# A change to a kernel

A Trainium2 kernel in Tile for eight cores. Each change is traced through the code before it is run; then its result is given, and at the end why.

## The inputs

From the reference program:

~~~python
D_MODEL = 2048
BATCH = 1
SEQ = 256
DEPTH = 1
N_META = 16
BLOCK = 128
PAD = BLOCK - N_META
ATT_WIDTH = D_MODEL // 2
ATT_HEAD_DIM = 64
ATT_Q_HEADS = ATT_WIDTH // ATT_HEAD_DIM
ATT_KV_HEADS = 2
ATT_GROUP = ATT_Q_HEADS // ATT_KV_HEADS
ATT_KV_WIDTH = ATT_KV_HEADS * ATT_HEAD_DIM
WINDOW = 128
ROPE_THETA = 10000.0
RET_WIDTH = D_MODEL - ATT_WIDTH
RET_HEAD_DIM = 256
RET_HEADS = RET_WIDTH // RET_HEAD_DIM
MIX_WIDTH = ATT_WIDTH + RET_WIDTH
SPLITS = [ATT_WIDTH,
          ATT_WIDTH + ATT_KV_WIDTH,
          ATT_WIDTH + 2 * ATT_KV_WIDTH,
          ATT_WIDTH + 2 * ATT_KV_WIDTH + RET_WIDTH,
          ATT_WIDTH + 2 * ATT_KV_WIDTH + 2 * RET_WIDTH,
          ATT_WIDTH + 2 * ATT_KV_WIDTH + 3 * RET_WIDTH]
IN_COLS = ATT_WIDTH + 2 * ATT_KV_WIDTH + 4 * RET_WIDTH
PEER_HEADS = 8
PEER_N_KEYS = 128
PEER_N_EXPERTS = PEER_N_KEYS * PEER_N_KEYS
PEER_D_KEY = 256
PEER_HALF = PEER_D_KEY // 2
PEER_TOPK = 16
PEER_TOKEN_BLOCK = 128
LN_EPS = 1e-5
def setup_float32(seed: int = 0) -> dict:
    key = jax.random.key(0)
    ks = jax.random.split(key, 16)
    nrm = lambda k, shape: jax.random.normal(k, shape, jnp.float32)
    x = nrm(ks[0], (BATCH, SEQ, D_MODEL))
    meta_tokens = nrm(ks[1], (N_META, D_MODEL))
    ln_in_g = 1.0 + 0.02 * nrm(ks[2], (D_MODEL,))
    ln_in_b = 0.02 * nrm(ks[3], (D_MODEL,))
    beta = DEEPNORM_BETA
    col_scale = jnp.concatenate([
        jnp.ones((ATT_WIDTH + ATT_KV_WIDTH,), jnp.float32),
        jnp.full((ATT_KV_WIDTH,), beta, jnp.float32),
        jnp.ones((2 * RET_WIDTH,), jnp.float32),
        jnp.full((RET_WIDTH,), beta, jnp.float32),
        jnp.ones((RET_WIDTH,), jnp.float32)])
    w_in = nrm(ks[4], (DEPTH, D_MODEL, IN_COLS)) * (D_MODEL ** -0.5) * col_scale
    att_sinks = 0.5 * nrm(ks[5], (DEPTH, ATT_Q_HEADS))
    w_out = nrm(ks[6], (DEPTH, MIX_WIDTH, D_MODEL)) * (MIX_WIDTH ** -0.5) * beta
    ln_mix_g = 1.0 + 0.02 * nrm(ks[7], (DEPTH, D_MODEL))
    ln_mix_b = 0.02 * nrm(ks[8], (DEPTH, D_MODEL))
    peer_wq = nrm(ks[9], (DEPTH, D_MODEL, PEER_HEADS * PEER_D_KEY)) * (D_MODEL ** -0.5)
    peer_subkeys = nrm(ks[10], (DEPTH, PEER_HEADS, 2, PEER_N_KEYS, PEER_HALF)) * (PEER_HALF ** -0.5)
    peer_u = nrm(ks[11], (DEPTH, PEER_N_EXPERTS, D_MODEL)) * (D_MODEL ** -0.5)
    peer_v = nrm(ks[12], (DEPTH, PEER_N_EXPERTS, D_MODEL)) * beta
    ln_ffn_g = 1.0 + 0.02 * nrm(ks[13], (DEPTH, D_MODEL))
    ln_ffn_b = 0.02 * nrm(ks[14], (DEPTH, D_MODEL))
    return {"x": x, "meta_tokens": meta_tokens, "ln_in_g": ln_in_g, "ln_in_b": ln_in_b,
            "w_in": w_in, "att_sinks": att_sinks, "w_out": w_out,
            "ln_mix_g": ln_mix_g, "ln_mix_b": ln_mix_b,
            "peer_wq": peer_wq, "peer_subkeys": peer_subkeys, "peer_u": peer_u, "peer_v": peer_v,
            "ln_ffn_g": ln_ffn_g, "ln_ffn_b": ln_ffn_b}
def setup_float32(seed=0):
    import zlib
    import numpy as np
    out = dict(_drawn_inputs(seed))
    spreads = {}
    factors = {'att_sinks': 8.0, 'ln_ffn_g': 2.779, 'ln_ffn_b': 2.788}
    for name, (base, spread) in spreads.items():
        noise = np.random.default_rng([zlib.crc32(name.encode()), seed]).standard_normal(out[name].shape)
        drawn = base * np.exp(spread * noise) if base else spread * noise
        out[name] = __import__('jax').numpy.asarray(drawn.astype(out[name].dtype))
    for name, factor in factors.items():
        out[name] = (out[name] * factor).astype(out[name].dtype)
    return out
def setup_inputs():
    return {k: jnp.asarray(v).astype(jnp.bfloat16) for k, v in setup_float32(0).items()}
~~~

## The kernel

This version passes the check below. Lines that stand in the diff are not repeated here, as marked.

~~~python
import ml_dtypes
import numpy as np
import concourse.bass as bass
import concourse.tile as tile
from concourse import mybir
BF = mybir.dt.bfloat16
F32 = mybir.dt.float32
U32 = mybir.dt.uint32
A = mybir.AluOpType
AF = mybir.ActivationFunctionType
AX = mybir.AxisListType
GROUPS = [list(range(8))]
ALL = ("core_a", "core_b", "hbm")
ALPHA = 2.0 ** 0.25
EPS = 1e-5
def input_shard_spec():
    return {
        "att_sinks": (None, ALL),
        "peer_wq": (None, None, ALL),
        "peer_subkeys": (None, ALL, None, None, None),
        "peer_u": (None, ALL, None),
        "peer_v": (None, ALL, None),
    }
def _tables():
    bf = ml_dtypes.bfloat16
    ident = np.eye(128, dtype=np.float32)
    sel = np.zeros((128, 8, 128), np.float32)
    for j in range(2):
        for q in range(4):
            for r in range(8):
                for i in range(16):
                    sel[r * 16 + i, j * 4 + q, q * 32 + j * 16 + i] = 1.0
    perm = np.zeros((128, 128), np.float32)
    for h in range(2):
        for d in range(32):
            perm[64 * h + d + 32, 64 * h + d] = -1.0
            perm[64 * h + d, 64 * h + d + 32] = 1.0
    quarter = np.zeros((128, 128), np.float32)
    for q in range(4):
        quarter[q, 32 * q:32 * q + 32] = 1.0
    q = np.arange(128)
    mask = np.full((128, 400), -1e30, np.float32)
    qp, kp = q[:, None] + 16, np.arange(144)[None, :]
    d = qp - kp
    mask[:, :144][(d >= 0) & (d < 128)] = 0.0
# ... lines 46 to 52 stand in the diff
        return (inv[rows][:, None] * pos[None, :]).astype(np.float32)
    aa = angles(64, np.arange(128) % 32)
    ar = angles(256, np.arange(128))
    blk = np.zeros((128, 128), np.float32)
    for p in range(128):
        blk[p, p % 32::32] = 0.25
    cf = np.concatenate([np.cos(aa), np.sin(aa), np.cos(ar), np.sin(ar), blk], 1).astype(np.float32)
    dec = np.zeros((4, 128, 640), np.float32)
    for h in range(4):
        g = 1.0 - 2.0 ** (-5.0 - h)
        for col, (k0, kn, q0, qn) in zip((0, 256, 512), ((0, 16, 16, 256), (16, 128, 16, 256), (144, 128, 144, 128))):
            rel = (q0 + np.arange(qn))[None, :] - (k0 + np.arange(kn))[:, None]
            dec[h, :kn, col:col + qn] = np.where(rel >= 0, np.exp(np.maximum(rel, 0) * np.log(g)), 0.0) / 16.0
    pc = np.zeros((8, 128, 4), np.float32)
    for c in range(8):
        pc[c, :, 0] = 16.0 * c
# ... lines 69 to 78 stand in the diff
    pc_d = nc.inline_tensor(pc_np, name="ccore")
    x = ins["x"][0]
    w_in, w_out, wq = ins["w_in"][0], ins["w_out"][0], ins["peer_wq"][0]
    sk = ins["peer_subkeys"][0, 0]
    u, v = ins["peer_u"][0], ins["peer_v"][0]
    out = outs[0][0]
    dma = nc.sync.dma_start
    def vec(k):
        return ins[k][0] if len(ins[k].shape) == 2 else ins[k][:]
    p0_cm = tc.sbuf_pool(name="p0", bufs=1)
    p0 = p0_cm.__enter__()
    stage_cm = tc.tile_pool(name="stage", bufs=4, side="right")
# ... lines 91 to 119 stand in the diff
    wrq = early.tile([128, 16, 256], BF, name="wrq")
# ... lines 121 to 154 stand in the diff
        rs = p0.tile([128, 1], F32, name=f"rs_{name}")
        nc.gpsimd.tensor_tensor(rs[:n, :], ve[:n, :], neghalf[:n, :], A.pow)
        return rs
    gbc = p0.tile([128, 2, 16], F32, name="gbc")
    hT = early.tile([128, 16, 272], BF, name="hT")
    def normalise(t, n, name):
        st = early.tile([128, 4, 6], F32, name=f"st_{name}")
        for k in range(4):
            nc.vector.bn_stats(st[:n, k, :], t[:, 512 * k:512 * k + 512])
        mv = early.tile([128, 2], F32, name=f"mv_{name}")
# ... lines 165 to 187 stand in the diff
        for c in range(16):
            nc.tensor.matmul(ps[:, :n], lhsT=w_ap(c), rhs=hT[:, c, c0:], start=c == 0, stop=c == 15)
        raw = early.tile([128, 272], BF, name=f"raw_{name}")
        nc.scalar.copy(raw[:, :n], ps[:, :n])
        rot = mm([128, 272])
        nc.tensor.matmul(rot[:, :n], lhsT=perm, rhs=raw[:, :n], start=True, stop=True)
        a = early.tile([128, 272], F32, name="ra", tag="ra")
        b = early.tile([128, 272], F32, name="rb", tag="rb")
        nc.vector.tensor_tensor(a[:, :n], ps[:, :n], cosa[:, c0:], A.mult)
        nc.vector.tensor_tensor(b[:, :n], rot[:, :n], sina[:, c0:], A.mult)
# ... lines 198 to 247 stand in the diff
        nc.tensor.matmul(sc[:, 0:144], lhsT=qT[hs, 0:128], rhs=kT[hs, 0:144], start=True, stop=True)
        nc.tensor.matmul(sc[:, 144:400], lhsT=qT[hs, 128:256], rhs=kT[hs, 16:272], start=True, stop=True)
        ss = early.tile([128, 400], F32, name=f"ss{h}")
        nc.vector.scalar_tensor_tensor(ss[:], sc[:], 0.125, mask, A.mult, A.add)
        p = early.tile([128, 400], BF, name=f"p{h}")
        sm = early.tile([128, 12], F32, name=f"sm{h}")
        for j, (a, b) in enumerate(((0, 144), (144, 400))):
            nc.vector.reduce_max(sm[:, j:j + 1], ss[:, a:b], axis=AX.X)
        nc.vector.tensor_scalar(sm[:, 2:4], sm[:, 0:2], sinkf[:, h:h + 1], -1.0, A.max, A.mult)
        for j, (a, b) in enumerate(((0, 144), (144, 400))):
            nc.scalar.activation(p[:, a:b], ss[:, a:b], AF.Exp, bias=sm[:, 2 + j:3 + j], accum_out=sm[:, 4 + j:5 + j])
            nc.scalar.activation(sm[:, 6 + j:7 + j], sinkf[:, h:h + 1], AF.Exp, bias=sm[:, 2 + j:3 + j])
        nc.vector.tensor_tensor(sm[:, 8:10], sm[:, 4:6], sm[:, 6:8], A.add)
# ... lines 261 to 266 stand in the diff
            nc.tensor.transpose(pt[:, 1 + k, :], p[:, 16 + 128 * k:144 + 128 * k], ident)
# ... lines 268 to 287 stand in the diff
        if j:
            pieces.append((vn[2][:, 0:256], at[:, 512:640]))
        for k, (vv, aa) in enumerate(pieces):
            nc.tensor.matmul(ps[:], lhsT=aa, rhs=vv, start=k == 0, stop=k == len(pieces) - 1)
        st = early.tile([128, 6], F32, name=f"gst{j}")
        mv = early.tile([128, 2], F32, name=f"gmv{j}")
        nc.vector.bn_stats(st[:], ps[:])
        nc.vector.bn_aggr(mv[:], st[:])
        rs = rsqrt_eps(mv[:, 1:2], 128, f"gn{j}")
# ... lines 297 to 334 stand in the diff
                inc = cc.remote_dma_broadcast_einops(recv[j][:], part[j][:], remote_sem=sem, rearrange="R (S p) f -> S (R p) f")
                cc.wait_inc(sem, inc, acquire=[recv[j][:]])
    def fold(recv):
        ps = mm([128, 512])
        for j in range(2):
# ... lines 340 to 370 stand in the diff
    h1t = [late.tile([128, 16, 32], BF, name=f"h1t{k}", tag=f"ht{k}") for k in range(2)]
    h1g = [late.tile([128, 8, 16, 32], BF, name=f"h1g{k}", tag="h1hi" if k == 0 else "aT") for k in range(2)]
    for k in range(2):
# ... lines 374 to 414 stand in the diff
        nc.tensor.transpose(ps[:, k, :], skr[:, k, :], ident)
    nc.vector.tensor_copy(skT[:], ps[:])
    qh = late.tile([128, 2, 256], BF, name="qh", tag="ht0")
    ql = late.tile([128, 2, 256], BF, name="ql", tag="ht1")
    qps = [mm([128, 256]) for _ in range(2)]
# ... lines 420 to 426 stand in the diff
    iota16 = late.tile([128, 16], F32, name="iota16")
    nc.gpsimd.iota(iota16[:], pattern=[[1, 16]], base=0, channel_multiplier=0, allow_small_or_imprecise_dtypes=True)
    iota_i2 = late.tile([128, 128, 16], BF, name="iota_i2")
    nc.gpsimd.iota(iota_i2[:], pattern=[[1, 128], [0, 16]], base=0, channel_multiplier=0, allow_small_or_imprecise_dtypes=True)
    iota_m = p0.tile([128, 16, 128], BF, name="iota_m", tag="part0")
    nc.gpsimd.iota(iota_m[:], pattern=[[1, 16], [0, 128]], base=0, channel_multiplier=0, allow_small_or_imprecise_dtypes=True)
    routes = []
    for j in range(2):
        js = slice(128 * j, 128 * j + 128)
        sps = mm([128, 2, 128])
        for p in range(2):
            for k, qq in enumerate((qh, ql)):
                nc.tensor.matmul(sps[:, p, :], lhsT=qq[:, p, js], rhs=skT[:, p, :], start=k == 0, stop=k == 1)
        s0 = late.tile([128, 2, 128], F32, name="s0", tag="s0")
        nc.vector.tensor_copy(s0[:], sps[:])
        s1 = late.tile([128, 2, 128], F32, name="s1", tag="scr")
        tv = late.tile([128, 2, 16], F32, name="tv", tag="tv")
        ti = late.tile([128, 2, 16], U32, name="ti", tag="ti")
        for p in range(2):
            nc.vector.max(tv[:, p, 0:8], s0[:, p, :])
            nc.vector.match_replace(s1[:, p, :], tv[:, p, 0:8], s0[:, p, :], -3.0e38)
            nc.vector.max(tv[:, p, 8:16], s1[:, p, :])
            nc.vector.max_index(ti[:, p, 0:8], tv[:, p, 0:8], s0[:, p, :])
            nc.vector.max_index(ti[:, p, 8:16], tv[:, p, 8:16], s1[:, p, :])
        tif = late.tile([128, 2, 16], F32, name="tif", tag="tif")
        nc.vector.tensor_copy(tif[:], ti[:])
        cand = late.tile([128, 16, 16], F32, name="cand", tag="cand")
        nc.vector.tensor_tensor(cand[:], tv[:, 0, :].unsqueeze(2).to_broadcast([128, 16, 16]), tv[:, 1, :].unsqueeze(1).to_broadcast([128, 16, 16]), A.add)
        cf2 = cand[:].rearrange("p a b -> p (a b)")
        cand1 = late.tile([128, 256], F32, name="cand1", tag="scr")
        fv = late.tile([128, 16], F32, name="fv", tag="fv")
        fi = late.tile([128, 16], U32, name="fi", tag="fi")
# ... lines 459 to 464 stand in the diff
        nc.vector.tensor_single_scalar(ab[:, 0, :], fi[:], 4, A.logical_shift_right)
        nc.vector.tensor_single_scalar(ab[:, 1, :], fi[:], 15, A.bitwise_and)
        abf = late.tile([128, 2, 16], F32, name="abf", tag="abf")
        nc.vector.tensor_copy(abf[:], ab[:])
        pkt = late.tile([128, 3, 16], BF, name="pkt", tag="pkt")
        idf = late.tile([128, 2, 16], F32, name="idf", tag="idf")
        for p in range(2):
            oh = late.tile([128, 16, 16], F32, name="oh", tag="scr")
            nc.vector.tensor_tensor(oh[:], abf[:, p, :].unsqueeze(2).to_broadcast([128, 16, 16]), iota16[:].unsqueeze(1).to_broadcast([128, 16, 16]), A.is_equal)
# ... lines 474 to 483 stand in the diff
        for k in range(3):
            nc.tensor.transpose(tp[:, k, :], pkt[:, k, :], ident)
        rsend = late.tile([16, 384], BF, name=f"rsend{j}")
        nc.vector.tensor_copy(rsend[:], tp[:].rearrange("p a b -> p (a b)"))
        rt = late.tile([128, 384], BF, name=f"rt_{j}")
        with tc.collective(replica_groups=GROUPS, shared_outs=[rt[:]], sems=1) as cc:
            (sem,) = cc.sems
            inc = cc.remote_dma_broadcast_einops(rt[:], rsend[:], remote_sem=sem, repeat="R p f -> S (R p) f")
# ... lines 492 to 534 stand in the diff
        inc = cc.remote_dma_broadcast_einops(every[:], yb[:], remote_sem=sem, repeat="R p f -> S p R f")
# ... lines 536 to 540 stand in the diff
~~~

## The check

Each version is built for the chip and then run in the instruction-level simulator with its race detector on. The run must end, and the outputs must be finite and agree with the reference within bounds. A version can fail by a data race, a semaphore race, a deadlock, NaN or inf, wrong values, a read of memory that it has not written, or a refusal by the build. The simulator fills memory that was never written with NaN and refuses most reads of bytes that still belong to an earlier tile. Tile gives a tile its slot at its first write; tiles of one tag take their slots in the order in which the code first writes them, while other ready work may be reordered; a deadlock over slots is found when the kernel is built. The race detector takes semaphore waits and drains, with what follows from them, as order. Queue order serves between TensorE's matmuls and transposes, except in the row-tile case below; on another engine it does not order a compute instruction's write after an earlier compute instruction's read, whatever the distance. It also counts as data races, when nothing orders them, two engines on one PSUM bank and 32-partition quadrant, reads included; two matmuls from different row tiles of one tiling mode into one bank and quadrant; and two Pool instructions in which different Q7 cores both read or both write the same 16 partitions, the cores being counted from each operand's start partition. A wait on an engine's compute instruction covers its earlier compute instructions. Most reads of SBUF or PSUM bytes last written under another tensor's name are refused, padding included.

## Change 1, to the kernel above

~~~diff
--- before.py
+++ after.py
@@ -46,7 +46,7 @@
     qp, kp = q[:, None] + 144, np.arange(256)[None, :] + 16
     d = qp - kp
     mask[:, 144:][(d >= 0) & (d < 128)] = 0.0
-    cb = np.concatenate([ident, sel.reshape(128, 1024), perm, quarter, mask], 1).astype(bf)
+    cb = np.concatenate([perm, quarter, mask, sel.reshape(128, 1024)], 1).astype(bf)
     pos = np.arange(272, dtype=np.float32)
     def angles(dh, rows):
         inv = (10000.0 ** (-np.arange(0, dh, 2, dtype=np.float32) / np.float32(dh))).astype(np.float32)
@@ -69,10 +69,11 @@
         pc[c, :, 1] = 1.0 - c % 2
         pc[c, :, 2] = c % 2
         pc[c, :, 3] = -0.5
-    return cb, cf, dec, pc
+    return ident.astype(bf), cb, cf, dec, pc
 def kernel(tc, ins, outs):
     nc = tc.nc
-    cb_np, cf_np, dec_np, pc_np = _tables()
+    id_np, cb_np, cf_np, dec_np, pc_np = _tables()
+    id_d = nc.inline_tensor(id_np, name="cid")
     cb_d = nc.inline_tensor(cb_np, name="cbf")
     cf_d = nc.inline_tensor(cf_np, name="cfp")
     dec_d = nc.inline_tensor(dec_np, name="cdec")
@@ -91,29 +92,41 @@
     stage = stage_cm.__enter__()
     tr_cm = tc.psum_pool(name="ptr", bufs=2)
     ptr = tr_cm.__enter__()
-    mm_cm = tc.psum_pool(name="pmm", bufs=6)
+    mm_cm = tc.psum_pool(name="pmm", bufs=4)
     pmm = mm_cm.__enter__()
+    putr_cm = tc.psum_pool(name="putr", bufs=2)
+    putr = putr_cm.__enter__()
     early_cm = tc.sbuf_pool(name="early", bufs=1)
     early = early_cm.__enter__()
     def mm(shape, dtype=F32):
         return pmm.tile(shape, dtype, name="mm", tag="mm")
-    def tr(shape):
-        return ptr.tile(shape, BF, name="tr", tag="tr")
-    xt = [p0.tile([128, 2048], BF, name=f"x{k}", tag=f"ut{15 - k}") for k in range(2)]
-    xm = p0.tile([16, 2048], BF, name="xm", tag="ut13")
-    dma(out=xt[0][:], in_=x[0:128, :])
-    cb = p0.tile([128, cb_np.shape[1]], BF, name="cb")
-    dma(out=cb[:], in_=cb_d[:, :])
+    def tr(shape, dtype=BF):
+        return ptr.tile(shape, dtype, name="tr", tag="tr")
+    def wide(name, tag):
+        return p0.tile([128, 2048], BF, name=name, tag=tag)
+    pid = nc.sync.partition_id()
+    hd, kv = pid // 2, pid // 4
+    wr = w_in.rearrange("(c p) n -> p c n", p=128)
+    order = tc.manual_schedule(engines={mybir.EngineType.SP})
+    order.__enter__()
+    xt = [wide(f"x{k}", f"recv{k}") for k in range(2)]
+    xm = p0.tile([16, 2048], BF, name="xm", tag="wqB")
+    for h in range(2):
+        dma(out=xt[0][:, 1024 * h:1024 * h + 1024], in_=x[0:128, 1024 * h:1024 * h + 1024])
+    dma(out=xm[:], in_=ins["meta_tokens"][:, :])
+    ident_t = p0.tile([128, 128], BF, name="ident")
+    dma(out=ident_t[:], in_=id_d[:, :])
+    for h in range(2):
+        dma(out=xt[1][:, 1024 * h:1024 * h + 1024], in_=x[128:256, 1024 * h:1024 * h + 1024])
     gbrow = p0.tile([16, 2, 128], BF, name="gbrow")
     dma(out=gbrow[:, 0, :], in_=ins["ln_in_g"].rearrange("(c p) -> c p", p=128))
     dma(out=gbrow[:, 1, :], in_=ins["ln_in_b"].rearrange("(c p) -> c p", p=128))
-    dma(out=xt[1][:], in_=x[128:256, :])
-    dma(out=xm[:], in_=ins["meta_tokens"][:, :])
-    ident, perm, quarter, mask = cb[:, 0:128], cb[:, 1152:1280], cb[:, 1280:1408], cb[:, 1408:1808]
-    sel = cb[:, 128:1152].rearrange("p (a b) -> p a b", a=8)
-    pid = nc.sync.partition_id()
-    hd, kv = pid // 2, pid // 4
-    wr = w_in.rearrange("(c p) n -> p c n", p=128)
+    un = []
+    def load_u(m):
+        t = stage.tile([128, 2048], BF, name="un")
+        dma(out=t[:], in_=u[128 * m:128 * m + 128, :])
+        un.append(t)
+    load_u(0)
     wak = early.tile([128, 16, 64], BF, name="wak")
     waq = early.tile([128, 16, 128], BF, name="waq")
     wrk = early.tile([128, 16, 256], BF, name="wrk")
@@ -121,34 +134,45 @@
     wnat = early.tile([128, 16, 448], BF, name="wnat")
     dma(out=wak[:], in_=wr[:, :, bass.ds(kv * 64 + 1024, 64)])
     dma(out=waq[:], in_=wr[:, :, bass.ds(pid * 128, 128)])
+    load_u(1)
+    cb = p0.tile([128, cb_np.shape[1]], BF, name="cb")
+    dma(out=cb[:, 0:656], in_=cb_d[:, 0:656])
     cf = p0.tile([128, cf_np.shape[1]], F32, name="cf")
     dma(out=cf[:], in_=cf_d[:, :])
+    dma(out=wrk[:], in_=wr[:, :, bass.ds(hd * 256 + 2304, 256)])
     pc = p0.tile([128, 4], F32, name="pc")
     dma(out=pc[:], in_=pc_d[bass.ds(pid, 1), :, :].rearrange("a p f -> (a p) f"))
-    dma(out=wrk[:], in_=wr[:, :, bass.ds(hd * 256 + 2304, 256)])
+    sink = p0.tile([128, 2], BF, name="sink")
+    dma(out=sink[:], in_=ins["att_sinks"][:, :].to_broadcast([128, 2]))
     dma(out=wrq[:], in_=wr[:, :, bass.ds(hd * 256 + 1280, 256)])
-    dec = early.tile([128, 640], F32, name="dec")
-    dma(out=dec[:], in_=dec_d[bass.ds(hd, 1), :, :].rearrange("a p f -> (a p) f"))
+    load_u(2)
     dma(out=wnat[:, :, 256:320], in_=wr[:, :, bass.ds(kv * 64 + 1152, 64)])
     dma(out=wnat[:, :, 0:256], in_=wr[:, :, bass.ds(hd * 256 + 3328, 256)])
     dma(out=wnat[:, :, 320:448], in_=wr[:, :, bass.ds(pid * 128 + 4352, 128)])
-    sink = p0.tile([128, 2], BF, name="sink")
-    dma(out=sink[:], in_=ins["att_sinks"][:, :].to_broadcast([128, 2]))
+    dec = early.tile([128, 640], F32, name="dec")
+    dma(out=dec[:], in_=dec_d[bass.ds(hd, 1), :, :].rearrange("a p f -> (a p) f"))
+    load_u(3)
+    wo = [early.tile([128, 2048], BF, name=f"wo{k}") for k in range(2)]
+    dma(out=wo[0][:], in_=w_out[bass.ds(pid * 128, 128), :])
+    dma(out=wo[1][:], in_=w_out[bass.ds(pid * 128 + 1024, 128), :])
+    dma(out=cb[:, 656:1680], in_=cb_d[:, 656:1680])
     xo = early.tile([128, 512], BF, name="xo")
     for q in range(4):
         dma(out=xo[32 * q:32 * q + 32, :], in_=x[bass.ds(pid * 32, 32), 512 * q:512 * q + 512])
-    gv = early.tile([4, 6, 512], BF, name="gv")
+    gv = [p0.tile([4, 3, 512], BF, name=f"gv{k}", tag=f"part{k}") for k in range(2)]
     for n, k in enumerate(("ln_in_g", "ln_in_b", "ln_mix_g", "ln_mix_b", "ln_ffn_g", "ln_ffn_b")):
-        dma(out=gv[:, n, :], in_=vec(k).rearrange("(q f) -> q f", q=4))
-    wo = [p0.tile([128, 2048], BF, name=f"wo{k}", tag=f"ut{11 + k}") for k in range(2)]
-    dma(out=wo[0][:], in_=w_out[bass.ds(pid * 128, 128), :])
-    dma(out=wo[1][:], in_=w_out[bass.ds(pid * 128 + 1024, 128), :])
+        dma(out=gv[n // 3][:, n % 3, :], in_=vec(k).rearrange("(q f) -> q f", q=4))
     skr = p0.tile([128, 2, 128], BF, name="skr")
     dma(out=skr[:], in_=sk.rearrange("a n c -> n a c"))
+    ident = ident_t[:]
+    perm, quarter, mask = cb[:, 0:128], cb[:, 128:256], cb[:, 256:656]
+    sel = cb[:, 656:1680].rearrange("p (a b) -> p a b", a=8)
     cosa, sina, cosr, sinr = (cf[:, 272 * k:272 * k + 272] for k in range(4))
     blk = cf[:, 1088:1216]
     neghalf = p0.tile([128, 1], F32, name="neghalf")
     nc.vector.memset(neghalf[:], -0.5)
+    ebase = p0.tile([128, 16], F32, name="ebase")
+    nc.vector.memset(ebase[:], float(np.exp(np.float64(1.0))))
     def rsqrt_eps(var_ap, n, name):
         ve = p0.tile([128, 1], F32, name=f"ve_{name}")
         nc.vector.tensor_scalar(ve[:n, :], var_ap, EPS, None, A.add)
@@ -165,23 +189,55 @@
         nc.vector.bn_aggr(mv[:n, :], st[:n, :, :])
         rs = rsqrt_eps(mv[:n, 1:2], n, name)
         nc.vector.tensor_scalar(t[:], t[:], mv[:n, 0:1], rs[:n, :], A.subtract, A.mult)
+    def normalise_act(t, n, name):
+        junk = p0.tile([16, 2048], BF, name="junk", tag="gb")
+        mv = early.tile([128, 8], F32, name=f"mv_{name}")
+        nc.scalar.activation(junk[:n, :], t[:], AF.Square, accum_out=mv[:n, 0:1])
+        nc.scalar.activation(junk[:n, :], t[:], AF.Identity, accum_out=mv[:n, 1:2])
+        nc.gpsimd.tensor_scalar(mv[:n, 2:4], mv[:n, 0:2], 1.0 / 2048, None, A.mult)
+        nc.gpsimd.tensor_tensor(mv[:n, 4:5], mv[:n, 3:4], mv[:n, 3:4], A.mult)
+        nc.gpsimd.tensor_tensor(mv[:n, 5:6], mv[:n, 2:3], mv[:n, 4:5], A.subtract)
+        nc.gpsimd.tensor_scalar(mv[:n, 5:6], mv[:n, 5:6], EPS, None, A.add)
+        nc.gpsimd.tensor_tensor(mv[:n, 6:7], mv[:n, 5:6], neghalf[:n, :], A.pow)
+        nc.gpsimd.tensor_tensor(mv[:n, 7:8], mv[:n, 3:4], mv[:n, 6:7], A.mult)
+        nc.gpsimd.tensor_scalar(mv[:n, 7:8], mv[:n, 7:8], -1.0, None, A.mult)
+        nc.scalar.activation(t[:], t[:], AF.Identity, bias=mv[:n, 7:8], scale=mv[:n, 6:7])
+    uT = []
+    evac = [0]
+    def transpose_u(m):
+        ut = p0.tile([128, 16, 128], BF, name="ut", tag=f"ut{m}")
+        uT.append(ut)
+        for b in range(2):
+            ps = putr.tile([128, 8, 128], BF, name="ups")
+            for c in range(8):
+                s = 1024 * b + 128 * c
+                nc.tensor.transpose(ps[:, c, :], un[m][:, s:s + 128], ident)
+            if evac[0] % 3 == 2:
+                nc.vector.tensor_copy(ut[:, 8 * b:8 * b + 8, :], ps[:])
+            else:
+                nc.scalar.copy(ut[:, 8 * b:8 * b + 8, :], ps[:])
+            evac[0] += 1
+        if m + 4 < 16:
+            load_u(m + 4)
     normalise(xt[0], 128, "x0")
-    g_ps = tr([128, 2, 16])
+    normalise_act(xm, 16, "xm")
+    normalise(xt[1], 128, "x1")
+    hps = [mm([128, 3, 272], BF) for _ in range(4)] + [tr([128, 3, 272]), tr([128, 1, 272])]
+    for c in range(16):
+        nc.tensor.transpose(hps[c // 3][:, c % 3, 16:144], xt[0][:, 128 * c:128 * c + 128], ident)
+    for c in range(16):
+        nc.tensor.transpose(hps[c // 3][:, c % 3, 0:16], xm[:, 128 * c:128 * c + 128], ident[:16, :16])
+    g_ps = putr.tile([128, 2, 16], BF, name="ups")
     for k in range(2):
         nc.tensor.transpose(g_ps[:, k, :], gbrow[:, k, :], ident[:16, :16])
     nc.vector.tensor_copy(gbc[:], g_ps[:])
-    normalise(xm, 16, "xm")
-    normalise(xt[1], 128, "x1")
     for c in range(16):
-        ps = tr([128, 272])
-        s = slice(128 * c, 128 * c + 128)
-        nc.tensor.transpose(ps[:, 0:16], xm[:, s], ident[:16, :16])
-        nc.tensor.transpose(ps[:, 16:144], xt[0][:, s], ident)
-        nc.tensor.transpose(ps[:, 144:272], xt[1][:, s], ident)
+        nc.tensor.transpose(hps[c // 3][:, c % 3, 144:272], xt[1][:, 128 * c:128 * c + 128], ident)
+        ps = hps[c // 3][:, c % 3, :]
         if c % 2:
-            nc.scalar.activation(hT[:, c, :], ps[:], AF.Identity, bias=gbc[:, 1, c:c + 1], scale=gbc[:, 0, c:c + 1])
+            nc.scalar.activation(hT[:, c, :], ps, AF.Identity, bias=gbc[:, 1, c:c + 1], scale=gbc[:, 0, c:c + 1])
         else:
-            nc.vector.tensor_scalar(hT[:, c, :], ps[:], gbc[:, 0, c:c + 1], gbc[:, 1, c:c + 1], A.mult, A.add)
+            nc.vector.tensor_scalar(hT[:, c, :], ps, gbc[:, 0, c:c + 1], gbc[:, 1, c:c + 1], A.mult, A.add)
     def rope_att(w_ap, c0, name):
         n = 272 - c0
         ps = mm([128, 272])
@@ -198,50 +254,15 @@
         r = early.tile([128, 272], BF, name=f"rope_{name}")
         nc.vector.tensor_tensor(r[:, :n], a[:, :n], b[:, :n], A.add)
         return r
-    ak2 = p0.tile([128, 16, 128], BF, name="ak2", tag="ut10")
+    ak2 = p0.tile([128, 16, 128], BF, name="ak2", tag="wqA")
     for k in range(2):
         nc.gpsimd.tensor_copy(ak2[:, :, 64 * k:64 * k + 64], wak[:])
+    transpose_u(0)
     kT = rope_att(lambda c: ak2[:, c, :], 0, "k")
     qT = rope_att(lambda c: waq[:, c, :], 16, "q")
-    def rope_ret(w, c0, name):
-        n = 272 - c0
-        p1, p2 = mm([128, 272]), mm([128, 272])
-        for e, ps in enumerate((p1, p2)):
-            for c in range(16):
-                nc.tensor.matmul(ps[:, :n], lhsT=w[:, c, 128 * e:128 * e + 128], rhs=hT[:, c, c0:], start=c == 0, stop=c == 15)
-        t = [early.tile([128, 272], F32, name=f"rt{k}", tag=f"rt{k}") for k in range(4)]
-        nc.vector.tensor_tensor(t[0][:, :n], p1[:, :n], cosr[:, c0:], A.mult)
-        nc.vector.tensor_tensor(t[1][:, :n], p2[:, :n], sinr[:, c0:], A.mult)
-        nc.vector.tensor_tensor(t[2][:, :n], p2[:, :n], cosr[:, c0:], A.mult)
-        nc.vector.tensor_tensor(t[3][:, :n], p1[:, :n], sinr[:, c0:], A.mult)
-        r = early.tile([128, 2, 272], BF, name=f"rret_{name}")
-        nc.vector.tensor_tensor(r[:, 0, :n], t[0][:, :n], t[1][:, :n], A.subtract)
-        nc.vector.tensor_tensor(r[:, 1, :n], t[2][:, :n], t[3][:, :n], A.add)
-        return r
-    rk = rope_ret(wrk, 0, "k")
-    rq = rope_ret(wrq, 16, "q")
-    spans = ((0, 16), (16, 128), (144, 128))
-    vn = []
-    gate = []
-    for k, (t0, n) in enumerate(spans):
-        ps = mm([128, 448])
-        cols = 320 if k == 0 else 448
-        for c in range(16):
-            nc.tensor.matmul(ps[:n, :cols], lhsT=hT[:, c, t0:t0 + n], rhs=wnat[:, c, :cols], start=c == 0, stop=c == 15)
-        vt = early.tile([128, 320], BF, name=f"vn{k}")
-        nc.scalar.copy(vt[:n, :], ps[:n, 0:320])
-        vn.append(vt)
-        if k:
-            th = early.tile([128, 128], F32, name=f"th{k}")
-            nc.scalar.activation(th[:], ps[:, 320:448], AF.Tanh, scale=0.5)
-            nc.vector.tensor_scalar(th[:], th[:], 0.5, 0.5, A.mult, A.add)
-            gt = early.tile([128, 128], F32, name=f"gt{k}")
-            nc.vector.tensor_tensor(gt[:], ps[:, 320:448], th[:], A.mult)
-            gate.append(gt)
     sinkf = p0.tile([128, 2], F32, name="sinkf")
     nc.vector.tensor_copy(sinkf[:], sink[:])
-    mixT = early.tile([128, 2, 256], BF, name="mixT")
-    o_att = mm([128, 256])
+    probs = []
     for h in range(2):
         hs = slice(64 * h, 64 * h + 64)
         sc = mm([128, 400])
@@ -261,6 +282,63 @@
         nc.vector.reciprocal(sm[:, 10:12], sm[:, 8:10])
         for j, (a, b) in enumerate(((0, 144), (144, 400))):
             nc.vector.tensor_scalar(p[:, a:b], p[:, a:b], sm[:, 10 + j:11 + j], None, A.mult)
+        probs.append(p)
+    def rope_ret(w, c0, name):
+        n = 272 - c0
+        p1, p2 = mm([128, 272]), mm([128, 272])
+        for e, ps in enumerate((p1, p2)):
+            for c in range(16):
+                nc.tensor.matmul(ps[:, :n], lhsT=w[:, c, 128 * e:128 * e + 128], rhs=hT[:, c, c0:], start=c == 0, stop=c == 15)
+        t = [early.tile([128, 272], F32, name=f"rt{k}", tag=f"rt{k}") for k in range(4)]
+        nc.vector.tensor_tensor(t[0][:, :n], p1[:, :n], cosr[:, c0:], A.mult)
+        nc.vector.tensor_tensor(t[3][:, :n], p1[:, :n], sinr[:, c0:], A.mult)
+        nc.vector.tensor_tensor(t[1][:, :n], p2[:, :n], sinr[:, c0:], A.mult)
+        nc.vector.tensor_tensor(t[2][:, :n], p2[:, :n], cosr[:, c0:], A.mult)
+        r = early.tile([128, 2, 272], BF, name=f"rret_{name}")
+        nc.vector.tensor_tensor(r[:, 0, :n], t[0][:, :n], t[1][:, :n], A.subtract)
+        nc.vector.tensor_tensor(r[:, 1, :n], t[2][:, :n], t[3][:, :n], A.add)
+        return r
+    rk = rope_ret(wrk, 0, "k")
+    transpose_u(1)
+    rq = rope_ret(wrq, 16, "q")
+    spans = ((0, 16), (16, 128), (144, 128))
+    at = early.tile([128, 640], BF, name="at")
+    for (t0, n), (c0, q0, qn) in zip(spans, ((0, 0, 256), (256, 0, 256), (512, 128, 128))):
+        ps = mm([128, 256])
+        for e in range(2):
+            nc.tensor.matmul(ps[:n, :qn], lhsT=rk[:, e, t0:t0 + n], rhs=rq[:, e, q0:q0 + qn], start=e == 0, stop=e == 1)
+        nc.vector.tensor_tensor(at[:n, c0:c0 + qn], ps[:n, :qn], dec[:n, c0:c0 + qn], A.mult)
+    transpose_u(2)
+    vn = []
+    gate = [None]
+    for k, (t0, n) in enumerate(spans):
+        ps = mm([128, 448])
+        cols = 320 if k == 0 else 448
+        for c in range(16):
+            nc.tensor.matmul(ps[:n, :cols], lhsT=hT[:, c, t0:t0 + n], rhs=wnat[:, c, :cols], start=c == 0, stop=c == 15)
+        vt = early.tile([128, 320], BF, name=f"vn{k}")
+        nc.scalar.copy(vt[:n, :], ps[:n, 0:320])
+        vn.append(vt)
+        if k:
+            th = early.tile([128, 128], F32, name=f"th{k}")
+            nc.scalar.activation(th[:], ps[:, 320:448], AF.Tanh, scale=0.5)
+            nc.vector.tensor_scalar(th[:], th[:], 0.5, 0.5, A.mult, A.add)
+            gt = early.tile([128, 128], F32, name=f"gt{k}")
+            nc.vector.tensor_tensor(gt[:], ps[:, 320:448], th[:], A.mult)
+            gate.append(gt)
+    transpose_u(3)
+    wq_r = wq.rearrange("(c p) n -> p c n", p=128)
+    wqs = [p0.tile([128, 8, 256], BF, name=f"wqs{k}", tag=f"wq{'AB'[k]}") for k in range(2)]
+    for k in range(2):
+        dma(out=wqs[k][:], in_=wq_r[:, 8 * k:8 * k + 8, :])
+    transpose_u(4)
+    mixT = early.tile([128, 2, 2, 8, 16], BF, name="mixT")
+    def by_tile(ap):
+        return ap.rearrange("p (s j i) -> p j s i", s=8, j=2)
+    o_att = mm([128, 256])
+    for h in range(2):
+        hs = slice(64 * h, 64 * h + 64)
+        p = probs[h]
         pt = tr([128, 4, 128])
         nc.tensor.transpose(pt[:16, 0, :], p[:, 0:16], ident)
         for k in range(3):
@@ -268,20 +346,16 @@
         ptm = early.tile([16, 128], BF, name=f"ptm{h}")
         pts = early.tile([128, 3, 128], BF, name=f"pts{h}")
         nc.vector.tensor_copy(ptm[:], pt[:16, 0, :])
-        nc.scalar.copy(pts[:], pt[:, 1:4, :])
+        nc.vector.tensor_copy(pts[:], pt[:, 1:4, :])
         vs = slice(256, 320)
         nc.tensor.matmul(o_att[hs, 0:128], lhsT=vn[0][:16, vs], rhs=ptm[:], start=True, stop=False)
         nc.tensor.matmul(o_att[hs, 0:128], lhsT=vn[1][:, vs], rhs=pts[:, 0, :], start=False, stop=True)
         nc.tensor.matmul(o_att[hs, 128:256], lhsT=vn[1][:, vs], rhs=pts[:, 1, :], start=True, stop=False)
         nc.tensor.matmul(o_att[hs, 128:256], lhsT=vn[2][:, vs], rhs=pts[:, 2, :], start=False, stop=True)
-    nc.vector.tensor_copy(mixT[:, 0, :], o_att[:])
-    at = early.tile([128, 640], BF, name="at")
-    for (t0, n), (c0, q0, qn) in zip(spans, ((0, 0, 256), (256, 0, 256), (512, 128, 128))):
-        ps = mm([128, 256])
-        for e in range(2):
-            nc.tensor.matmul(ps[:n, :qn], lhsT=rk[:, e, t0:t0 + n], rhs=rq[:, e, q0:q0 + qn], start=e == 0, stop=e == 1)
-        nc.vector.tensor_tensor(at[:n, c0:c0 + qn], ps[:n, :qn], dec[:n, c0:c0 + qn], A.mult)
-    rT = tr([128, 2, 128])
+    nc.vector.tensor_copy(mixT[:, 0, :, :, :], by_tile(o_att[:]))
+    transpose_u(5)
+    transpose_u(6)
+    rT = tr([128, 256])
     for j in range(2):
         ps = mm([128, 256])
         pieces = [(vn[0][:16, 0:256], at[:16, 128 * j:128 * j + 128]), (vn[1][:, 0:256], at[:, 256 + 128 * j:384 + 128 * j])]
@@ -297,38 +371,34 @@
         o1 = early.tile([128, 128], F32, name=f"o1_{j}")
         nc.vector.tensor_scalar(o1[:], ps[:, 0:128], pc[:, 1:2], None, A.mult)
         nc.vector.scalar_tensor_tensor(o1[:], ps[:, 128:256], pc[:, 2:3], o1[:], A.mult, A.add)
-        nc.vector.tensor_scalar(o1[:], o1[:], mv[:, 0:1], rs[:], A.subtract, A.mult)
+        nc.vector.scalar_tensor_tensor(o1[:], o1[:], mv[:, 0:1], gate[1 + j][:], A.subtract, A.mult)
         ob = early.tile([128, 128], BF, name=f"ob_{j}")
-        nc.vector.tensor_tensor(ob[:], o1[:], gate[j][:], A.mult)
-        nc.tensor.transpose(rT[:, j, :], ob[:], ident)
-    nc.vector.tensor_copy(mixT[:, 1, :], rT[:].rearrange("p a b -> p (a b)"))
-    h_own = early.tile([128, 512], F32, name="h_own")
-    gb = p0.tile([128, 6, 512], BF, name="gb")
-    for n in range(6):
-        ps = mm([128, 512])
-        nc.tensor.matmul(ps[:], lhsT=quarter[:4, :], rhs=gv[:, n, :], start=True, stop=True)
-        nc.scalar.copy(gb[:, n, :], ps[:])
-    def ln_own(src, dst, n, name):
+        nc.vector.tensor_scalar(ob[:], o1[:], rs[:], None, A.mult)
+        nc.tensor.transpose(rT[:, 128 * j:128 * j + 128], ob[:], ident)
+    nc.vector.tensor_copy(mixT[:, 1, :, :, :], by_tile(rT[:]))
+    gb = p0.tile([128, 6, 512], BF, name="gb", tag="gb")
+    def load_gb(rows):
+        for n in rows:
+            ps = mm([128, 512])
+            nc.tensor.matmul(ps[:], lhsT=quarter[:4, :], rhs=gv[n // 3][:, n % 3, :], start=True, stop=True)
+            nc.scalar.copy(gb[:, n, :], ps[:])
+    def ln_own(src, tmp, dst, n, name):
         st = p0.tile([128, 6], F32, name=f"ost_{name}")
-        mv = p0.tile([128, 4], F32, name=f"omv_{name}")
+        mv = p0.tile([128, 2], F32, name=f"omv_{name}")
         nc.vector.bn_stats(st[:], src[:])
-        nc.vector.bn_aggr(mv[:, 0:2], st[:])
-        nc.vector.tensor_tensor(mv[:, 2:3], mv[:, 0:1], mv[:, 0:1], A.mult)
-        nc.vector.tensor_tensor(mv[:, 1:2], mv[:, 1:2], mv[:, 2:3], A.add)
+        nc.vector.bn_aggr(mv[:], st[:])
+        nc.vector.scalar_tensor_tensor(mv[:, 1:2], mv[:, 0:1], mv[:, 0:1], mv[:, 1:2], A.mult, A.add)
         ps = mm([128, 2])
-        nc.tensor.matmul(ps[:], lhsT=blk, rhs=mv[:, 0:2], start=True, stop=True)
+        nc.tensor.matmul(ps[:], lhsT=blk, rhs=mv[:], start=True, stop=True)
         m2 = p0.tile([128, 4], F32, name=f"om2_{name}")
         nc.vector.tensor_copy(m2[:, 0:2], ps[:])
-        nc.vector.tensor_tensor(m2[:, 2:3], m2[:, 0:1], m2[:, 0:1], A.mult)
-        nc.vector.tensor_tensor(m2[:, 3:4], m2[:, 1:2], m2[:, 2:3], A.subtract)
-        rs = rsqrt_eps(m2[:, 3:4], 128, f"o{name}")
-        nc.vector.tensor_scalar(dst[:], src[:], m2[:, 0:1], rs[:], A.subtract, A.mult)
-        nc.vector.tensor_tensor(dst[:], dst[:], gb[:, n, :], A.mult)
-        nc.vector.tensor_tensor(dst[:], dst[:], gb[:, n + 1, :], A.add)
-    ln_own(xo, h_own, 0, "in")
-    def token_cols(ap, j):
-        return ap.rearrange("p (s j i) -> p j s i", s=8, j=2)[:, j, :, :]
-    def exchange_add(part, recv, name):
+        nc.vector.scalar_tensor_tensor(m2[:, 2:3], m2[:, 0:1], m2[:, 0:1], m2[:, 1:2], A.mult, A.subtract)
+        nc.vector.tensor_scalar(m2[:, 3:4], m2[:, 2:3], -1.0, EPS, A.mult, A.add)
+        rs = p0.tile([128, 1], F32, name=f"ors_{name}")
+        nc.gpsimd.tensor_tensor(rs[:], m2[:, 3:4], neghalf[:], A.pow)
+        nc.vector.scalar_tensor_tensor(tmp[:], src[:], m2[:, 0:1], gb[:, n, :], A.subtract, A.mult)
+        nc.vector.scalar_tensor_tensor(dst[:], tmp[:], rs[:], gb[:, n + 1, :], A.mult, A.add)
+    def exchange_add(part, recv):
         for j in range(2):
             with tc.collective(replica_groups=GROUPS, shared_outs=[recv[j][:]], sems=1) as cc:
                 (sem,) = cc.sems
@@ -340,31 +410,30 @@
             for q in range(4):
                 nc.tensor.matmul(ps[:], lhsT=sel[:, 4 * j + q, :], rhs=recv[j][:, 512 * q:512 * q + 512], start=j + q == 0, stop=j * 4 + q == 7)
         return ps
-    def wide(name, j):
-        return p0.tile([128, 2048], BF, name=f"{name}{j}", tag=f"{name}{j}")
-    part = [wide("part", j) for j in range(2)]
-    recv = [wide("recv", j) for j in range(2)]
-    mixP = early.tile([128, 2, 2, 128], BF, name="mixP")
-    for k in range(2):
-        for j in range(2):
-            nc.vector.tensor_copy(mixP[:, k, j, :].rearrange("p (s i) -> p s i", s=8), token_cols(mixT[:, k, :], j))
+    h_own = early.tile([128, 512], F32, name="h_own")
+    part = [wide(f"mp{j}", f"part{j}") for j in range(2)]
+    recv = [wide(f"mr{j}", f"recv{j}") for j in range(2)]
+    load_gb(range(6))
+    ln_own(xo, h_own, h_own, 0, "in")
     for j in range(2):
         for d in range(4):
             ps = mm([128, 512])
             for k in range(2):
-                nc.tensor.matmul(ps[:], lhsT=mixP[:, k, j, :], rhs=wo[k][:, 512 * d:512 * d + 512], start=k == 0, stop=k == 1)
+                nc.tensor.matmul(ps[:], lhsT=mixT[:, k, j, :, :].rearrange("p s i -> p (s i)"), rhs=wo[k][:, 512 * d:512 * d + 512], start=k == 0, stop=k == 1)
             if d % 2:
                 nc.vector.tensor_copy(part[j][:, 512 * d:512 * d + 512], ps[:])
             else:
                 nc.scalar.copy(part[j][:, 512 * d:512 * d + 512], ps[:])
-    exchange_add(part, recv, "mix")
+    for m in range(7, 10):
+        transpose_u(m)
+    exchange_add(part, recv)
     pre = p0.tile([128, 512], F32, name="pre")
     nc.vector.scalar_tensor_tensor(pre[:], h_own[:], ALPHA, fold(recv)[:], A.mult, A.add)
     early_cm.__exit__(None, None, None)
     late_cm = tc.tile_pool(name="late", bufs=1, reuse_waits="tile")
     late = late_cm.__enter__()
     h1 = p0.tile([128, 512], F32, name="h1")
-    ln_own(pre, h1, 2, "mix")
+    ln_own(pre, pre, h1, 2, "mix")
     h1b = [late.tile([128, 512], BF, name=f"h1b{k}") for k in range(2)]
     nc.vector.tensor_copy(h1b[0][:], h1[:])
     nc.vector.tensor_tensor(h1b[1][:], h1[:], h1b[0][:], A.subtract)
@@ -374,41 +443,18 @@
         ps = tr([128, 4, 128])
         for f in range(4):
             nc.tensor.transpose(ps[:, f, :], h1b[k][:, 128 * f:128 * f + 128], ident)
-        for f in range(4):
-            nc.vector.tensor_copy(h1t[k][:].rearrange("p (q f) t -> p f q t", f=4)[:, f, :, :], ps[:, f, :].rearrange("p (q t) -> p q t", q=4))
+        nc.vector.tensor_copy(h1t[k][:].rearrange("p (q f) t -> p f q t", f=4), ps[:].rearrange("p f (q t) -> p f q t", q=4))
         with tc.collective(replica_groups=GROUPS, shared_outs=[h1g[k][:]], sems=1) as cc:
             (sem,) = cc.sems
             inc = cc.remote_dma_broadcast_einops(h1g[k][:].rearrange("p r c t -> p r (c t)"), h1t[k][:].rearrange("p c t -> p (c t)"), remote_sem=sem, repeat="R p f -> S p R f")
             cc.wait_inc(sem, inc, acquire=[h1g[k][:]])
     def h1m(k, c):
         return h1g[k][:, :, c, :].rearrange("p r (j i) -> p j r i", j=2)
-    wqs = p0.tile([128, 16, 256], BF, name="wqs", tag="wqA")
-    dma(out=wqs[:], in_=wq.rearrange("(c p) n -> p c n", p=128))
-    uT = []
-    ev = 0
-    for m in range(16):
-        ut = p0.tile([128, 16, 128], BF, name="ut", tag=f"ut{m}")
-        uT.append(ut)
-        un = stage.tile([128, 2048], BF, name="un")
-        dma(out=un[:], in_=u[128 * m:128 * m + 128, :])
-        for b in range(2):
-            ps = tr([128, 8, 128])
-            for c in range(8):
-                s = 1024 * b + 128 * c
-                nc.tensor.transpose(ps[:, c, :], un[:, s:s + 128], ident)
-            if ev % 5 in (1, 3):
-                nc.scalar.copy(ut[:, 8 * b:8 * b + 8, :], ps[:])
-            else:
-                nc.vector.tensor_copy(ut[:, 8 * b:8 * b + 8, :], ps[:])
-            ev += 1
+    for m in range(10, 16):
+        transpose_u(m)
     stage_cm.__exit__(None, None, None)
     stage2_cm = tc.tile_pool(name="stage2", bufs=1, side="right", reuse_waits="tile")
     stage2 = stage2_cm.__enter__()
-    vt = []
-    for m in range(16):
-        t = (late if m < 12 else stage2).tile([128, 2048], BF, name=f"v{m}")
-        dma(out=t[:], in_=v[128 * m:128 * m + 128, :])
-        vt.append(t)
     skT = late.tile([128, 2, 128], BF, name="skT")
     ps = tr([128, 2, 128])
     for k in range(2):
@@ -420,7 +466,7 @@
     for k in range(2):
         for p in range(2):
             for c in range(16):
-                nc.tensor.matmul(qps[p][:], lhsT=wqs[:, c, 128 * p:128 * p + 128], rhs=h1m(k, c), start=k + c == 0, stop=k == 1 and c == 15)
+                nc.tensor.matmul(qps[p][:], lhsT=wqs[c // 8][:, c % 8, 128 * p:128 * p + 128], rhs=h1m(k, c), start=k + c == 0, stop=k == 1 and c == 15)
     for p in range(2):
         nc.scalar.copy(qh[:, p, :], qps[p][:])
         nc.vector.tensor_tensor(ql[:, p, :], qps[p][:], qh[:, p, :], A.subtract)
@@ -459,6 +505,10 @@
         nc.vector.max(fv[:, 0:8], cf2)
         nc.vector.match_replace(cand1[:], fv[:, 0:8], cf2, -3.0e38)
         nc.vector.max(fv[:, 8:16], cand1[:])
+        sm = late.tile([128, 4], F32, name="rsm", tag="rsm")
+        ge = late.tile([128, 16], F32, name="ge", tag="ge")
+        nc.vector.tensor_scalar(ge[:], fv[:], fv[:, 0:1], None, A.subtract)
+        nc.gpsimd.tensor_tensor(ge[:], ebase[:], ge[:], A.pow)
         nc.vector.max_index(fi[:, 0:8], fv[:, 0:8], cf2)
         nc.vector.max_index(fi[:, 8:16], fv[:, 8:16], cand1[:])
         ab = late.tile([128, 2, 16], U32, name="ab", tag="ab")
@@ -474,10 +524,7 @@
             nc.vector.tensor_tensor(oh[:], oh[:], tif[:, p, :].unsqueeze(1).to_broadcast([128, 16, 16]), A.mult)
             nc.vector.reduce_sum(idf[:, p, :], oh[:], axis=AX.X)
         nc.vector.tensor_copy(pkt[:, 0:2, :], idf[:])
-        sm = late.tile([128, 4], F32, name="rsm", tag="rsm")
-        ge = late.tile([128, 16], F32, name="ge", tag="ge")
-        nc.vector.tensor_scalar(sm[:, 0:1], fv[:, 0:1], -1.0, None, A.mult)
-        nc.scalar.activation(ge[:], fv[:], AF.Exp, bias=sm[:, 0:1], accum_out=sm[:, 1:2])
+        nc.vector.reduce_sum(sm[:, 1:2], ge[:], axis=AX.X)
         nc.vector.reciprocal(sm[:, 2:3], sm[:, 1:2])
         nc.vector.tensor_scalar(pkt[:, 2, :], ge[:], sm[:, 2:3], None, A.mult)
         tp = tr([16, 3, 128])
@@ -492,43 +539,53 @@
             cc.wait_inc(sem, inc, acquire=[rt[:]])
         routes.append(rt)
     aT = late.tile([128, 16, 2, 128], BF, name="aT", tag="aT")
+    vt = []
+    for m in range(8):
+        t = (stage2 if m < 4 else late).tile([128, 2048], BF, name=f"v{m}")
+        dma(out=t[:], in_=v[128 * m:128 * m + 128, :])
+        vt.append(t)
     for m in range(16):
         ps = mm([128, 256])
         for c in range(16):
             nc.tensor.matmul(ps[:], lhsT=uT[m][:, c, :], rhs=h1m(0, c), start=c == 0, stop=c == 15)
         nc.scalar.activation(aT[:, m, :, :].rearrange("p a b -> p (a b)"), ps[:], AF.Gelu)
-    am = p0.tile([128, 2, 16, 128], BF, name="am", tag="wqA")
+        if m < 8:
+            t = p0.tile([128, 2048], BF, name=f"v{m + 8}", tag=f"ut{m}")
+            dma(out=t[:], in_=v[128 * (m + 8):128 * (m + 9), :])
+            vt.append(t)
+    am = late.tile([128, 2, 16, 128], BF, name="am")
     for j in range(2):
         rt = routes[j]
         i1l = late.tile([128, 128], BF, name=f"i1l{j}")
         nc.vector.tensor_scalar(i1l[:], rt[:, 0:128], pc[:, 0:1], None, A.subtract)
         nc.vector.tensor_tensor(am[:, j, :, :], i1l[:].unsqueeze(1).to_broadcast([128, 16, 128]), iota_m[:], A.is_equal)
         nc.vector.tensor_tensor(am[:, j, :, :], am[:, j, :, :], rt[:, 256:384].unsqueeze(1).to_broadcast([128, 16, 128]), A.mult)
-    for j in range(2):
-        rt = routes[j]
         for g in range(4):
-            gps = mm([128, 32, 16])
+            gps = tr([128, 32, 16], F32)
             for half in range(2):
                 t0 = 32 * g + 16 * half
-                bm = p0.tile([128, 128, 16], BF, name="bm", tag=f"recv{half}")
+                bm = late.tile([128, 128, 16], BF, name="bm", tag=f"bm{(2 * g + half) % 3}")
                 nc.vector.tensor_tensor(bm[:], rt[:, 128 + t0:144 + t0].unsqueeze(1).to_broadcast([128, 128, 16]), iota_i2[:], A.is_equal)
                 for t in range(16):
                     nc.tensor.matmul(gps[:, 16 * half + t, :], lhsT=bm[:, :, t], rhs=am[:, j, :, t0 + t], start=True, stop=True)
             w = aT[:, :, j, 32 * g:32 * g + 32]
             nc.vector.tensor_tensor(w, gps[:].rearrange("p t m -> p m t"), w, A.mult)
-        part[j] = wide("part", j)
+    part = [wide(f"fp{j}", f"part{j}") for j in range(2)]
+    for j in range(2):
         for d in range(4):
             ps = mm([128, 512])
             for m in range(16):
                 nc.tensor.matmul(ps[:], lhsT=aT[:, m, j, :], rhs=vt[m][:, 512 * d:512 * d + 512], start=m == 0, stop=m == 15)
-            nc.scalar.copy(part[j][:, 512 * d:512 * d + 512], ps[:])
-    recv = [wide("recv", j) for j in range(2)]
-    exchange_add(part, recv, "ffn")
+            if j and d == 3:
+                nc.scalar.copy(part[j][:, 512 * d:512 * d + 256], ps[:, 0:256])
+                nc.vector.tensor_copy(part[j][:, 512 * d + 256:512 * d + 512], ps[:, 256:512])
+            else:
+                nc.scalar.copy(part[j][:, 512 * d:512 * d + 512], ps[:])
+    recv = [wide(f"fr{j}", f"recv{j}") for j in range(2)]
+    exchange_add(part, recv)
     nc.vector.scalar_tensor_tensor(pre[:], h1[:], ALPHA, fold(recv)[:], A.mult, A.add)
-    y = pre
-    ln_own(pre, y, 4, "ffn")
     yb = late.tile([128, 512], BF, name="yb")
-    nc.vector.tensor_copy(yb[:], y[:])
+    ln_own(pre, pre, yb, 4, "ffn")
     every = late.tile([128, 8, 512], BF, name="every", tag="aT")
     with tc.collective(replica_groups=GROUPS, shared_outs=[every[:]], sems=1) as cc:
         (sem,) = cc.sems
@@ -536,5 +593,6 @@
         cc.wait_inc(sem, inc, acquire=[every[:]])
     for q in range(4):
         dma(out=out.rearrange("(r t) d -> t r d", r=8)[:, :, 512 * q:512 * q + 512], in_=every[32 * q:32 * q + 32, :, :])
-    for cm in (late_cm, mm_cm, tr_cm, stage2_cm, p0_cm):
+    order.__exit__(None, None, None)
+    for cm in (late_cm, putr_cm, mm_cm, tr_cm, stage2_cm, p0_cm):
         cm.__exit__(None, None, None)
~~~

### Trace

1. Inventory, in diff order.
- Tables: `cb` is reordered to perm, quarter, mask, sel; ident gets its own tensor.
- Pools: `pmm` 6→4, new `putr` 2; `manual_schedule` on SP.
- x tiles move to tags recv0/recv1, `xm` to wqB, `gv` to part0/part1, `wo` to `early`. `load_u` uses a four-slot stage.
- New `ebase`, `normalise_act` (junk in tag gb), `transpose_u`, `hps`.
- ak2 in wqA; rope, softmax, `at` and `vn` reordered; `wqs` split over wqA/wqB; `mixT` becomes 5-D; gate gets a leading None.
- `ln_own` rewritten, `h1t` copied once, router exp on Pool, `v` loads moved, `am`/`bm` in `late`, gps in tag tr, last `part` copy split, `yb` written directly, pool exits changed.

2. Table columns. perm 0:128, quarter 128:256, mask 256:656, sel 656:1680. 128+128+400=656, plus 1024=1680. The two DMAs, 0:656 and 656:1680, cover all of it. `ident` is read from `ident_t`, loaded whole. These agree.

3. PSUM banks. ptr 2 + pmm 4 + putr 2 = 8 of 8. Does `g_ps`, named "ups", take a separate tag? The old `vt` loop put differently named tiles, all assigned to `t`, in a pool of one buffer and kept twelve alive, so a given name sets the tag. putr stays at 2 banks.

4. `hps`: four mm tiles and two tr tiles. A [3,272] BF tile is 1632 bytes, inside a bank. c=0 → tile 0 row 0; c=7 → tile 2 row 1; c=14 → tile 4 row 2; c=15 → tile 5 row 0, whose shape is [1,272]. Columns 0:16, 16:144 and 144:272 fill 272. Can a later transpose damage an earlier one in the same bank? The Trainium skill's PSUM page says a 2-byte transpose writes word pairs, in place if runs are even and start on 4 bytes, and clears bits rather than data. Offsets 0, 32 and 288 bytes, plus 544 per row, satisfy this. ACT and DVE alternate on one bank with PE still writing it; Tile orders same-bank accesses of two engines. The first `rope_att` mm tile takes `hps[0]`'s slot after its readers, none of which need a new mm slot.

5. `normalise_act`: accumulations give Σx² and Σx, scaled to mv[2]=E[x²], mv[3]=mean. mv[5]=E[x²]−mean²+eps, mv[6]=rstd, mv[7]=−mean·rstd. The final Identity gives x·rstd−mean·rstd, as required. Pool touches SBUF only, always from partition 0, so the same Q7 core owns each partition. Every mv column is written before it is read.

6. SBUF during `early`, in bytes.
- p0: sixteen ut 65536; recv 8192; part 8192; wqA/wqB 8192; gb 6144; ident 256; cb 3360; cf 4864; skr 512; gbrow 512; pre+h1 4096 = 109856. Smalls: gbc 128, ebase 64, four 32-byte tiles 128, ve/rs 256, twelve ln tiles 384 = 960.
- stage: 16384.
- early: weights with wo 45056; dec 2560; xo 1024; hT 8704; ra/rb 2176; raw 1088; rope 1088; ss 3200; p 1600; rt 4352; rret 2176; at 1280; vn 1920; th 1024; gt 1024; mixT 1024; ptm 512; pts 1536; o1 1024; ob 512; h_own 2048 = 84928. Smalls: 192+64+32+128+64+64 = 544.
Total 212672. The skill's SBUF page gives 224−16 KiB, that is 212992. It fits narrowly. In `late`, roughly 70 KiB replaces about 83 KiB, with stage2 at the same 16384.

7. SP in fixed order: can a load wait on something behind it? `load_u(0..3)` fill four fresh slots. `load_u(4)` needs the transposes of `un[0]`, which need ident and `un[0]`, both issued earlier. `load_u(10)`, inside `transpose_u(6)`, needs `un[6]`, issued in `transpose_u(2)`. `load_u(15)` comes in `transpose_u(11)`, which leaves 12 to 15 resident. Weights, `dec`, `wo`, `sel` and `gv` all precede `load_u(4)`. `wqs[0]` waits for the k-rope matmuls on ak2, `wqs[1]` for xm's transposes; both depend only on earlier loads. v0–v3 wait for the last stage readers. v8 waits for the `uT[0]` matmuls, which need `h1g`, exchanged earlier. No cycle.

8. Tag sequences. part0: gv0 → mp0 → iota_m → fp0. All six `load_gb` rows precede the mp writes; fp follows every `am` read of `iota_m`. recv0: x0 → mr0 → fr0, with x0's readers ending at the `hT` transposes; peers write under a collective naming it in `shared_outs`. gb: junk → gb, junk never read. ut{m}: uT → v{m+8}, the DMA coming after that m's 16 matmuls. aT: `h1g[1]` → aT → every; q matmuls are the last use of `h1g[1]`, since `h1m(0, c)` reads tag h1hi.

9. Values around attention and retention. `by_tile` maps token 32s+16j+i to [j,s,i], the mapping of `token_cols`; `mixT[:, k, j]` flattens to 128 contiguous columns. gate is [None, g1, g2], so j=0 uses span (16,128) and j=1 uses (144,128), as before. (o1−mean)·gate·rs equals the former product. `o_att` keeps one mm slot, and nothing in the h loop requests another.

10. `ln_own`: mv1 = mean²+var. m2[2] = m0²−E[x²] = −var; m2[3] = var+eps. tmp=(src−mean)·g, dst=tmp·rs+b. Aliasing tmp with src (`pre`) is elementwise in place. It matches.

11. Router: ge = fv−fv[0], then e**ge on Pool from SBUF. `ebase` is filled with 2.71828 over 16 columns. max returns descending order, so column 0 is the maximum and exponents are ≤0: no inf. The sum over 16 replaces the accumulator; sm[1] is written before the reciprocal.

12. Expert phase. vt is appended 0..7, then m=0 → v8 and m=7 → v15, so index equals block. gps in F32 is 2048 bytes, one bank in tag tr. bm rotates 0,1,2,0 under Tile's waits; `am[:, j]` is filled before each j's matmuls. The last `ps` is read by ACT (0:256) and DVE (256:512) in one bank. Could these collide? Bank-level tracking serialises two engines, so it closes. The `h1t` copy has matching [4,4,32] views, every byte written.

13. Exits: late, putr, mm, tr reverse the PSUM entry order. No fault was found. The riskiest new access is the shared-bank `hps` transposes with readers on two engines, closed by Tile's same-bank ordering and the in-place word pairing; the space margin is narrow but positive. The forecast is a pass.

Verdict before the run: it passes the check (chance of passing: 80 in 100).

### Result

The version passed the check.

## Why change 1 passed

A near version deadlocked:

~~~text
concourse.bass_interp.DeadlockException: Deadlock detected!
Tile junk_222 (needed by I-224, InstActivation from kernel.py::201) is waiting for a slot of tag 'part0' of pool 'p0' (bufs=1); all of that tag's slots are held by gv0_166.
Tile un_176 (needed by I-177, InstDMACopy from kernel.py::125) is waiting for a slot of tag 'un' (without tag= or offset=, a tile's tag is its name) of pool 'stage' (bufs=4); all of that tag's slots are held by un_126, un_135, un_147, un_154.
If the tiles on a line above must be live at the same time, raise bufs= for their tag or give some of them another tag.
[cut]
~~~

From that version to this one (the hunks that bear on the fault; 6 others are left out):

~~~diff
--- before.py
+++ after.py
@@ -91,8 +91,10 @@
     stage_cm = tc.tile_pool(name="stage", bufs=4, side="right")
     stage = stage_cm.__enter__()
-    tr_cm = tc.psum_pool(name="ptr", bufs=3)
+    tr_cm = tc.psum_pool(name="ptr", bufs=2)
     ptr = tr_cm.__enter__()
-    mm_cm = tc.psum_pool(name="pmm", bufs=5)
+    mm_cm = tc.psum_pool(name="pmm", bufs=4)
     pmm = mm_cm.__enter__()
+    putr_cm = tc.psum_pool(name="putr", bufs=2)
+    putr = putr_cm.__enter__()
     early_cm = tc.sbuf_pool(name="early", bufs=1)
     early = early_cm.__enter__()
@@ -163,12 +165,4 @@
     skr = p0.tile([128, 2, 128], BF, name="skr")
     dma(out=skr[:], in_=sk.rearrange("a n c -> n a c"))
-    for m in range(4, 8):
-        load_u(m)
-    wq_r = wq.rearrange("(c p) n -> p c n", p=128)
-    wqs = [p0.tile([128, 8, 256], BF, name=f"wqs{k}", tag=f"wq{'AB'[k]}") for k in range(2)]
-    for k in range(2):
-        dma(out=wqs[k][:], in_=wq_r[:, 8 * k:8 * k + 8, :])
-    for m in range(8, 16):
-        load_u(m)
     ident = ident_t[:]
     perm, quarter, mask = cb[:, 0:128], cb[:, 128:256], cb[:, 256:656]
@@ -197,5 +191,5 @@
         nc.vector.tensor_scalar(t[:], t[:], mv[:n, 0:1], rs[:n, :], A.subtract, A.mult)
     def normalise_act(t, n, name):
-        junk = p0.tile([16, 2048], BF, name="junk", tag="part0")
+        junk = p0.tile([16, 2048], BF, name="junk", tag="gb")
         mv = early.tile([128, 8], F32, name=f"mv_{name}")
         nc.scalar.activation(junk[:n, :], t[:], AF.Square, accum_out=mv[:n, 0:1])
@@ -215,5 +209,5 @@
         uT.append(ut)
         for b in range(2):
-            ps = tr([128, 8, 128])
+            ps = putr.tile([128, 8, 128], BF, name="ups")
             for c in range(8):
                 s = 1024 * b + 128 * c
@@ -224,13 +218,15 @@
                 nc.scalar.copy(ut[:, 8 * b:8 * b + 8, :], ps[:])
             evac[0] += 1
+        if m + 4 < 16:
+            load_u(m + 4)
     normalise(xt[0], 128, "x0")
     normalise_act(xm, 16, "xm")
     normalise(xt[1], 128, "x1")
-    hps = [mm([128, 3, 272], BF) for _ in range(5)] + [tr([128, 1, 272])]
+    hps = [mm([128, 3, 272], BF) for _ in range(4)] + [tr([128, 3, 272]), tr([128, 1, 272])]
     for c in range(16):
         nc.tensor.transpose(hps[c // 3][:, c % 3, 16:144], xt[0][:, 128 * c:128 * c + 128], ident)
     for c in range(16):
         nc.tensor.transpose(hps[c // 3][:, c % 3, 0:16], xm[:, 128 * c:128 * c + 128], ident[:16, :16])
-    g_ps = tr([128, 2, 16])
+    g_ps = putr.tile([128, 2, 16], BF, name="ups")
     for k in range(2):
         nc.tensor.transpose(g_ps[:, k, :], gbrow[:, k, :], ident[:16, :16])
@@ -262,4 +258,5 @@
     for k in range(2):
         nc.gpsimd.tensor_copy(ak2[:, :, 64 * k:64 * k + 64], wak[:])
+    transpose_u(0)
     kT = rope_att(lambda c: ak2[:, c, :], 0, "k")
     qT = rope_att(lambda c: waq[:, c, :], 16, "q")
@@ -370,5 +377,5 @@
         nc.tensor.transpose(rT[:, 128 * j:128 * j + 128], ob[:], ident)
     nc.vector.tensor_copy(mixT[:, 1, :, :, :], by_tile(rT[:]))
-    gb = p0.tile([128, 6, 512], BF, name="gb")
+    gb = p0.tile([128, 6, 512], BF, name="gb", tag="gb")
     def load_gb(rows):
         for n in rows:
@@ -442,5 +451,5 @@
     def h1m(k, c):
         return h1g[k][:, :, c, :].rearrange("p r (j i) -> p j r i", j=2)
-    for m in range(16):
+    for m in range(10, 16):
         transpose_u(m)
     stage_cm.__exit__(None, None, None)
~~~

The easiest place to break is a one-slot tag in `p0`. Tiles of a tag are first written in code order (stated with the check), so an early scratch tile must not queue behind a tile whose readers need that scratch work finished.

The near version gave `junk` tag `part0`, already held by `gv0`. The message names this pair: `junk_222` waits, `gv0_166` holds. `gv0` is freed only by the `load_gb` matmuls. These take `mm` slots after the `hps` tiles, whose readers need the normalised `xm`, and `normalise_act` writes `junk` first. That closes the cycle.

Here `junk` has `tag="gb"`. Its only accesses are two ACT writes, nothing reads it, and the `gb` tile is first written much later by `load_gb`. `part0` then runs `gv0`, `mp0`, `iota_m`, `fp0`.

The message's second line shows `un_176` waiting on all four `un` slots. The near version issued every `load_u` up front, with all transposes after the `h1g` exchange. Here each load from the fifth follows its slot's transposes: `if m + 4 < 16: load_u(m + 4)`, with `ups` tiles in their own pool `putr`. Whether the `un` wait was a cycle of its own or likely only stood behind the first is not run.

The trace in hindsight. The forecast was right. Step 8 decided it, with the chains "gb: junk → gb" and "part0: gv0 → mp0"; step 7 covered the stage slots against the SP order. The recount of step 6 gives 109856+960+16384+84928+544 = 212672, narrowly under the limit of about 208 KiB. The pass settles that the build found room and no slot cycle, and that the simulator accepted the `hps` transposes with two reading engines. It settles nothing about the chip. Step 3's guess that a tile's name is its tag is confirmed by the message's "a tile's tag is its name".

To carry over. When scratch or preloaded tiles are moved onto a shared one-slot tag, list the tiles in first-write order and check that the holder's last reader does not depend, through other pools' slots too, on the tile that waits. With a fixed DMA order, check also that each reload follows its slot's readers.
